# A change to a kernel

A Trainium2 kernel in Tile for eight cores. Each change is traced through the code before it is run; then its result is given, and at the end why.

## The inputs

From the reference program:

~~~python
D_MODEL = 1024
BATCH = 1
SEQ = 1024
DEPTH = 2
N_A = DEPTH // 2
N_B = DEPTH - N_A
HEAD_DIM = 64
N_HEADS = D_MODEL // HEAD_DIM
N_META = 16
BLOCK = 128
PAD = BLOCK - N_META
D_DECAY_LORA = max(32, int(round(1.8 * D_MODEL ** 0.5 / 32)) * 32)
D_AAA_LORA = max(32, int(round(1.8 * D_MODEL ** 0.5 / 32)) * 32)
D_MV_LORA = max(32, int(round(1.3 * D_MODEL ** 0.5 / 32)) * 32)
D_GATE_LORA = max(32, int(round(0.6 * D_MODEL ** 0.8 / 32)) * 32)
D_FF = int(math.ceil(8 * D_MODEL / 3 / 256)) * 256
CONV_WIDTH = 3
GN_EPS = 64e-5
RMS_EPS = 1e-6
kernel_name = "yoco_rwkv7_stickbreaking_hybrid"
~~~

The reference program's inputs, by name, type and shape, before any split over the cores:

~~~text
x: bfloat16 [1, 1024, 1024]
meta_tokens: bfloat16 [16, 1024]
norm_mix_g: bfloat16 [2, 1024]
norm_ffn_g: bfloat16 [2, 1024]
ffn_up: bfloat16 [2, 1024, 5632]
ffn_conv_w: bfloat16 [2, 3, 5632]
ffn_conv_b: bfloat16 [2, 5632]
ffn_down: bfloat16 [2, 2816, 1024]
rw_mix: bfloat16 [1, 6, 1024]
rw_wr: bfloat16 [1, 1024, 1024]
rw_wk: bfloat16 [1, 1024, 1024]
rw_wv: bfloat16 [1, 1024, 1024]
rw_wo: bfloat16 [1, 1024, 1024]
rw_w0: bfloat16 [1, 1024]
rw_w1: bfloat16 [1, 1024, 64]
rw_w2: bfloat16 [1, 64, 1024]
rw_a0: bfloat16 [1, 1024]
rw_a1: bfloat16 [1, 1024, 64]
rw_a2: bfloat16 [1, 64, 1024]
rw_g1: bfloat16 [1, 1024, 160]
rw_g2: bfloat16 [1, 160, 1024]
rw_kk: bfloat16 [1, 1024]
rw_ka: bfloat16 [1, 1024]
rw_rk: bfloat16 [1, 16, 64]
rw_lnx_g: bfloat16 [1, 1024]
rw_lnx_b: bfloat16 [1, 1024]
rw_v0: bfloat16 [0, 1024]
rw_v1: bfloat16 [0, 1024, 32]
rw_v2: bfloat16 [0, 32, 1024]
kv_norm_g: bfloat16 [1024]
sb_wk: bfloat16 [1024, 1024]
sb_wv: bfloat16 [1024, 1024]
sb_wq: bfloat16 [1, 1024, 1024]
sb_wo: bfloat16 [1, 1024, 1024]
final_norm_g: bfloat16 [1024]
~~~

## The kernel

This version passes the check below. Parts that the changes do not touch are left out, as marked.

~~~python
from contextlib import ExitStack
import numpy as np
import concourse.bass as bass
from concourse import mybir
from concourse.kernels.custom_comms.mesh import tile_mesh_alltoall_device
from concourse.libnrt import PhysicalAddress, get_dma_mask_from_physical, logical_to_physical_core_id
AF = mybir.ActivationFunctionType
OP = mybir.AluOpType
BF = mybir.dt.bfloat16
HF = mybir.dt.float16
F32 = mybir.dt.float32
G8 = [list(range(8))]
L, D, NM, T, NC_ = 1040, 1024, 16, 130, 8
E0 = T + 4
E1 = T + 2
FF, F2 = 2816, 5632
C = 64
NCH = 17
LP = NCH * C
NPAIR = 9
LN2 = float(np.log(2.0))
GN_EPS, RMS_EPS = 64e-5, 1e-6
def input_shard_spec():
    ax = ("core_a", "core_b", "hbm")
    return {
        "rw_kk": (None, ax),
        "rw_ka": (None, ax),
        "rw_rk": (None, ax, None),
        "rw_lnx_g": (None, ax),
        "rw_lnx_b": (None, ax),
    }
def _consts():
# ... lines 33 to 39 left out
    i64 = ((p % 64) == np.arange(64)[None, :]).astype(np.float32)
    nst = -(p > c).astype(np.float32)
    nstc = -(p <= c).astype(np.float32)
    am = (p < c).astype(np.float32)
    parts = dict(ident=ident, mask=np.concatenate([lt, le, lt, le, gt], 1), bones=bones, i64=i64, nst=nst, nstc=nstc, nbg=-30000.0 * (1.0 - am), neg=-np.ones((128, 128), np.float32))
    offs, cols, o = {}, [], 0
    for k, v in parts.items():
        offs[k] = (o, v.shape[1])
        cols.append(v)
        o += v.shape[1]
    return np.ascontiguousarray(np.concatenate(cols, 1).astype(np.float16)), offs
def kernel(tc, ins, outs):
    nc = tc.nc
    V, A, P, PE = nc.vector, nc.scalar, nc.gpsimd, nc.tensor
# ... lines 54 to 56 left out
    def evac(out, in_):
        flip[0] ^= 1
        if flip[0]:
            A.copy(out, in_)
        else:
            V.tensor_copy(out, in_)
# ... lines 63 to 66 left out
    with cpool as cp, wpool as wp:
        def slab_rows(w2d, k0, n=4, gate=None, gate_fn=None):
            t = wp.tile([128, 4, 1024], BF, name="slab", tag="slab")
            if gate is not None:
                (gate_fn or P.tensor_copy)(t[0:1, 0, 0:1], gate)
            nc.sync.dma_start(out=t[:, 0:n, :], in_=w2d[k0 * 128:(k0 + n) * 128, :].rearrange("(k p) n -> p k n", p=128))
            return t
        def slab_cols(w2d, c0, gate=None):
            t = wp.tile([128, 8, 512], BF, name="slabc", tag="slab")
            if gate is not None:
                P.tensor_copy(t[0:1, 0, 0:1], gate)
            nc.sync.dma_start(out=t[:], in_=w2d[:, c0:c0 + 512].rearrange("(k p) n -> p k n", p=128))
            return t
        def two(w2d, gate=None, gate_fn=None):
            return [slab_rows(w2d, 0, gate=gate, gate_fn=gate_fn), slab_rows(w2d, 4)]
        def ksl(slabs, kt, m):
            return slabs[kt // 4][:, kt % 4, m * 128:(m + 1) * 128]
        cst = cp.tile([128, cnp.shape[1]], HF, name="cst")
        A.dma_start(out=cst[:, 0:128], in_=cdram[:, 0:128])
        A.preload_act_table_set("natural_log_exp_and_others")
        def cc(name):
            o, n = coff[name]
            return cst[:, o:o + n]
        ident = cc("ident")
        identb = cp.tile([128, 128], BF, name="identb")
        V.tensor_copy(identb[:], ident)
        ones = cp.tile([128, 128], BF, name="ones")
        V.memset(ones[:], 1.0)
        mb = cp.tile([128, E0], BF, name="mb")
        V.memset(mb[:], 1.0)
        V.memset(mb[:, 0:2], 0.0)
        epsr = cp.tile([128, 1], F32, name="epsr")
        V.memset(epsr[:], RMS_EPS)
        epsg = cp.tile([128, 1], F32, name="epsg")
        V.memset(epsg[:], GN_EPS)
        bkk = cp.tile([128, 1], F32, name="bkk")
        V.memset(bkk[:], 10.0 * LN2)
        H = cp.tile([128, 8, E0], F32, name="H")
        VT = cp.tile([128, 112], F32, name="VT")
        CV = [cp.tile([128, 4, 44], F32, name=f"CV{i}") for i in range(2)]
        YG = cp.tile([128, 4 + LP], HF, name="YG")
# ... lines 108 to 111 left out
        for nme in "kvrg":
            rcv[nme] = rp.tile([128, LP], HF, name=f"r_{nme}")
            P.memset(rcv[nme][:, L:LP], 0.0)
        rwa = rp.tile([128, 2, LP], HF, name="r_wa")
# ... lines 116 to 118 left out
        AR = p1.tile([128, 2, LP], BF, name="AR")
        ARc = AR[:].rearrange("p a (c s) -> p a c s", s=C)
        PP = p1.tile([128, NCH, C + 1], F32, name="PP")
        aF = p1.tile([128, NCH, C], HF, name="aF")
        bt = p1.tile([128, NCH, C], BF, name="bt")
        kt = p1.tile([128, NCH, C], BF, name="kt")
        bh = p1.tile([128, NCH, C], HF, name="bh")
        kh = p1.tile([128, NCH, C], HF, name="kh")
        bvb = p1.tile([128, LP], HF, name="bvb")
        SS = p1.tile([128, NCH + 1, C], HF, name="SS")
# ... lines 129 to 133 left out
        ET = mybir.EngineType
        with tc.sbuf_pool(name="p0", bufs=1) as sp, tc.psum_pool(name="q0", bufs=8) as pp, tc.manual_schedule(engines={ET.PE, ET.Activation, ET.DVE, ET.SP}):
            def bank(dt=F32):
                return pp.tile([128, 512 if dt is F32 else 1024], dt, name="bk", tag="bk")
            xa = sp.tile([128, 1024], BF, name="xa")
            xm = sp.tile([22, 1024], BF, name="xm")
            offx = nc.s_assert_within(pid * T - 20 * s1, 0, 890, skip_runtime_bounds_check_because="core 0 starts at 0, core 7 at 890")
            xin = ins["x"][0]
            vA = sp.tile([64, 128], BF, name="vA")
            vB = p1.tile([32, 128], BF, name="vB")
            vC = sp.tile([5, 128], BF, name="vC")
# ... lines 145 to 149 left out
            w1t = sp.tile([128, 8, 64], BF, name="w1t")
            a1t = sp.tile([128, 8, 64], BF, name="a1t")
            g1t = sp.tile([128, 8, 160], BF, name="g1t")
            w2t = sp.tile([65, 1024], BF, name="w2t")
            a2t = sp.tile([65, 1024], BF, name="a2t")
# ... lines 155 to 160 left out
            def vec(t, nm, r0, n):
                nc.sync.dma_start(out=t[r0:r0 + n, :], in_=ins[nm][:].flatten().rearrange("(r p) -> r p", p=128))
# ... lines 163 to 175 left out
            vt = sp.tile([128, 64], F32, name="vt")
            vtb = sp.tile([128, 64], BF, name="vtb")
# ... lines 178 to 180 left out
            sq = sp.tile([128, 1024], BF, name="sq")
            ss = sp.tile([128, 2], F32, name="ss")
            V.memset(ss[:], 1.0)
            A.activation(sq[:], xa[:], AF.Square, accum_out=ss[:, 0:1])
            nm_ = sp.tile([22, 1024], HF, name="nm_")
            V.scalar_tensor_tensor(nm_[:], xm[:], 1.0, xm[:], OP.mult, OP.mult, accum_out=ss[0:22, 1:2])
            rs = sp.tile([128, 2], F32, name="rs")
            A.activation(rs[:], ss[:], AF.Ln, scale=1.0 / D, bias=epsr[:])
            A.activation(rs[:], rs[:], AF.Exp, scale=-0.5)
            na = sp.tile([128, 1024], HF, name="na")
            V.tensor_scalar(na[:], xa[:], rs[:, 0:1], None, OP.mult)
            V.tensor_scalar(nm_[:], xm[:], rs[0:22, 1:2], None, OP.mult)
            def vb(i, n, k=8):
                return vtb[:, i:i + k].unsqueeze(2).to_broadcast([128, k, n])
            xpn = sp.tile([128, 8, 154], HF, name="xpn")
            V.memset(xpn[:, :, 0:4], 0.0)
# ... lines 197 to 212 left out
            xpr = sp.tile([128, 8, 154], BF, name="xpr")
# ... lines 214 to 225 left out
            ng = sp.tile([128, 8, T], HF, name="ng")
            dx = sp.tile([128, 8, T], HF, name="dx")
            V.tensor_copy(ng[:], xpn[:, :, bass.ds(off + 4, T)])
            V.tensor_tensor(dx[:], xpn[:, :, bass.ds(off + 3, T)], ng[:], OP.subtract)
            def mix_tile():
                return sp.tile([128, 8, T], HF, name="mx", tag="mx", bufs=4)
            def mixed_v(i):
                m = mix_tile()
                for k in range(8):
                    V.scalar_tensor_tensor(m[:, k, :], dx[:, k, :], vt[:, 16 + 8 * i + k:17 + 8 * i + k], ng[:, k, :], OP.mult, OP.add)
                return m
            def mixed_a(i):
                m = mix_tile()
                for k in range(8):
                    A.activation(m[:, k, :], dx[:, k, :], AF.Copy, scale=vt[:, 16 + 8 * i + k:17 + 8 * i + k])
                V.tensor_tensor(m[:], m[:], ng[:], OP.add)
                return m
            def mixed_p(i):
                m = mix_tile()
                P.tensor_tensor(m[:], dx[:], vb(16 + 8 * i, T), OP.mult)
                P.tensor_tensor(m[:], m[:], ng[:], OP.add)
                return m
            sndt = [wp.tile([128, 4096], HF, name="slabh", tag="slab") for _ in range(2)]
            snd = {}
# ... lines 250 to 253 left out
            def a2a(nme):
                tile_mesh_alltoall_device(tc, by8(rcv[nme]), snd[nme], replica_groups=G8)
# ... lines 256 to 264 left out
            tw = sp.tile([65, T], HF, name="tw")
            ta = sp.tile([65, T], HF, name="ta")
# ... lines 267 to 271 left out
            for ia, (nme, w2, tt, sc) in enumerate((("w", w2t, tw, -0.5 * float(np.exp(-0.5))), ("a", a2t, ta, -0.5))):
                tmp = sp.tile([128, 8, T], F32, name="tmp", bufs=2)
                for g in range(3):
                    m0, n = 3 * g, min(3, 8 - 3 * g)
                    b = bank()
                    for j in range(n):
                        PE.matmul(b[:, j * T:(j + 1) * T], w2[:, (m0 + j) * 128:(m0 + j + 1) * 128], tt[:], start=True, stop=True)
                    A.activation(tmp[:, m0:m0 + n, :], b[:, 0:n * T].rearrange("p (m t) -> p m t", m=n), AF.Tanh, scale=0.5)
                V.tensor_scalar(swa[:, ia], tmp[:], sc, sc, OP.mult, OP.add)
            tile_mesh_alltoall_device(tc, rwa[:, :, 0:L].rearrange("p a (r t) -> p a r t", r=8), swa, "R P a S F -> S P a R F", replica_groups=G8)
            xg = mixed_a(5)
            def proj(dst, slabs, src, g0=0, g1=3):
                for g in range(g0, g1):
                    m0, n = 3 * g, min(3, 8 - 3 * g)
                    b = bank()
                    for j in range(n):
                        for k in range(8):
                            PE.matmul(b[:, j * T:(j + 1) * T], ksl(slabs, k, m0 + j), src[:, k, :], start=(k == 0), stop=(k == 7))
                    A.copy(dst[:, m0:m0 + n, :], b[:, 0:n * T].rearrange("p (m t) -> p m t", m=n))
# ... lines 291 to 303 left out
            gs = wp.tile([128, 4096], BF, name="slabg", tag="slab")
            g2a, g2b = gs[:, 0:1024], gs[0:32, 1024:2048]
            cvr = gs[0:88, 2048:2560].rearrange("p (l a t) -> p l a t", l=2, a=2)
            tg1 = p1.tile([128, T], HF, name="tg1")
            tg2 = p1.tile([32, T], HF, name="tg2")
            A.activation(tg1[:], b[:, 0:T], AF.Tanh, scale=0.5)
            A.activation(tg2[:], b2[0:32, 0:T], AF.Tanh, scale=0.5)
            wv = [slab_rows(ins["rw_wv"][0], 0, gate=tg2[0:1, 0:1], gate_fn=A.copy)]
            V.tensor_scalar(tg1[:], tg1[:], 0.5, 0.5, OP.mult, OP.add)
            V.tensor_scalar(tg2[:], tg2[:], 0.5, 0.5, OP.mult, OP.add)
            A.preload_act_table_set("natural_log_exp_and_others")
            proj(snd["r"], wr, xr, 0, 2)
# ... lines 316 to 328 left out
            cum = wp.tile([128, 2048], F32, name="slabf", tag="slab")[:, 0:LP]
            Pinv = wp.tile([128, 2048], F32, name="slabf", tag="slab")[:, 0:LP].rearrange("p (c s) -> p c s", s=C)
            rn = wp.tile([128, 2048], F32, name="slabf", tag="slab")[:, 0:LP]
            hb = wp.tile([128, 4096], HF, name="slabh", tag="slab")
# ... lines 333 to 335 left out
            cumc = cum.rearrange("p (c s) -> p c s", s=C)
            V.tensor_tensor_scan(cum, fl(kh), rwa[:, 0, :], 0.0, OP.mult, OP.add)
            A.activation(PP[:, :, 1:C + 1], cumc, AF.Exp)
            A.activation(Pinv, cumc, AF.Exp, scale=-1.0)
            k2 = wp.tile([128, 4096], HF, name="slabh", tag="slab")[:, 0:LP].rearrange("p (c s) -> p c s", s=C)
            k2f = k2.rearrange("p c s -> p (c s)")
            kam = sp.tile([128, 2], F32, name="kam")
            V.tensor_scalar(kam[:, 0:1], kav, -1.0, None, OP.mult)
            V.tensor_scalar(kam[:, 1:2], kav, -1.0, 1.0, OP.mult, OP.add)
            t1 = aF
            V.tensor_scalar(by8(fl(t1)), by8(rwa[:, 1, :]), kam[:, 0:1], kam[:, 1:2], OP.mult, OP.add)
            V.memset(k2[:, L // C, L % C:], 0.0)
            V.tensor_tensor(by8(k2f), by8(rcv["k"]), by8(fl(t1)), OP.mult)
            for o, n in pieces:
                b = bank()
                PE.matmul(b[:, 0:n], cc("bones"), fl(ksq)[:, o:o + n], start=True, stop=True)
                V.tensor_scalar(rn[:, o:o + n], b[:, 0:n], 1e-24, float(2.0 ** 20), OP.max, OP.mult)
            for sl in (slice(0, 512), slice(512, LP)):
                A.activation(rn[:, sl], rn[:, sl], AF.Ln)
                A.activation(rn[:, sl], rn[:, sl], AF.Exp, scale=-0.5, bias=bkk[:])
            def keys1(lo, hi):
                V.scalar_tensor_tensor(kknf[:, lo:hi], rcv["k"][:, lo:hi], kkv, rn[:, lo:hi], OP.mult, OP.mult)
                hl = min(hi, L)
                V.tensor_tensor(nbf[:, lo:hl], kknf[:, lo:hl], rwa[:, 1, lo:hl], OP.mult)
            def keys2(lo, hi):
                c0, c1 = lo // C, hi // C
                V.tensor_tensor(aF[:, c0:c1], kkn[:, c0:c1], PP[:, c0:c1, 0:C], OP.mult)
                A.copy(ARc[:, 0, c0:c1], aF[:, c0:c1])
                V.tensor_tensor(bt[:, c0:c1], nb[:, c0:c1], Pinv[:, c0:c1], OP.mult)
                V.tensor_tensor(kt[:, c0:c1], k2[:, c0:c1], Pinv[:, c0:c1], OP.mult)
            def keys3(lo, hi):
                c0, c1 = lo // C, hi // C
                V.tensor_tensor(ARc[:, 1, c0:c1], rv["r"][:, c0:c1], PP[:, c0:c1, 1:C + 1], OP.mult)
            def keys4(lo, hi):
                c0, c1 = lo // C, hi // C
                V.tensor_tensor(bh[:, c0:c1], nb[:, c0:c1], Ph[:, c0:c1], OP.mult)
                V.tensor_tensor(kh[:, c0:c1], k2[:, c0:c1], Ph[:, c0:c1], OP.mult)
# ... lines 373 to 377 left out
            for kh_ in range(2):
                for g in range(3):
                    m0, n = 3 * g, min(3, 8 - 3 * g)
                    for j in range(n):
                        for k in range(4 * kh_, 4 * kh_ + 4):
                            PE.matmul(bvs[g][:, j * T:(j + 1) * T], ksl(wv, k, m0 + j), xv[:, k, :], start=(k == 0 and j == 0), stop=(k == 7), skip_group_check=True)
                    if kh_:
                        A.copy(snd["v"][:, m0:m0 + n, :], bvs[g][:, 0:n * T].rearrange("p (m t) -> p m t", m=n))
            a2a("v")
            brk = p1.tile([128, 128], HF, name="brk")
            mones = p1.tile([128, 128], HF, name="mones")
            cen = p1.tile([128, 128], HF, name="cen")
            gl = p1.tile([128, LP], HF, name="gl")
            bog = p1.tile([128, LP], HF, name="bog")
            V.tensor_scalar(brk[:], cc("bones"), rkv, None, OP.mult)
            V.tensor_scalar(mones[:], cc("bones"), 1.0 / 64, None, OP.mult)
            V.scalar_tensor_tensor(cen[:], cc("bones"), -1.0 / 64, ident, OP.mult, OP.add)
            def gate():
                for g in range(3):
                    m0, n = 3 * g, min(3, 8 - 3 * g)
                    b = b1()
                    for j in range(n):
                        PE.matmul(b[:, j * T:(j + 1) * T], g2a[:, (m0 + j) * 128:(m0 + j + 1) * 128], tg1[:], start=True, stop=False)
                        PE.matmul(b[:, j * T:(j + 1) * T], g2b[:, (m0 + j) * 128:(m0 + j + 1) * 128], tg2[:], start=False, stop=True)
                    A.copy(snd["g"][:, m0:m0 + n, :], b[:, 0:n * T].rearrange("p (m t) -> p m t", m=n))
                    yield
                a2a("g")
                wo0.extend(two(ins["rw_wo"][0], rcv["g"][0:1, 0:1]))
                yield
# ... lines 407 to 429 left out
        with ExitStack():
# ... lines 431 to 433 left out
            with tc.sbuf_pool(name="p1b", bufs=5) as st, tc.psum_pool(name="q1b", bufs=8) as pp:
                def b1(dt=F32):
                    return pp.tile([128, 512 if dt is F32 else 1024], dt, name="b1", tag="b1")
                load = {"A": 0.0, "V": 0.0}
                def ev(out, in_, cols):
                    ca, cv = load["A"] + cols * 0.83 + 60, load["V"] + cols * 1.04 + 65
                    if ca <= cv:
                        load["A"] = ca
                        A.copy(out, in_)
                    else:
                        load["V"] = cv
                        V.tensor_copy(out, in_)
                def mm(out, l, r, start=False):
                    PE.matmul(out, l, r, start=start, stop=True, skip_group_check=True)
                hsl = [slice(64 * h, 64 * h + 64) for h in range(2)]
                def scan_chunk(c, QG):
                    j = c % 2
                    b = b1()
                    for h in range(2):
                        mm(b[hsl[h], 0:64], ident[hsl[h], hsl[h]], QG[hsl[h], j, 2, :], True)
                    for h in range(2):
                        mm(b[hsl[h], 0:64], QG[hsl[h], j, 0, :], SS[hsl[h], c, :])
                    V.scalar_tensor_tensor(SS[:, c + 1, :], SS[:, c, :], PP[:, c, C:C + 1], b[:, 0:64], OP.mult, OP.add)
                    load["V"] += 200
                fin = ((0, 512), (512, 384), (896, 192))
                def bonus(g):
                    o, n = fin[g]
                    bb = b1()
                    PE.matmul(bb[:, 0:n], brk[:], bvb[:, o:o + n], start=True, stop=True)
                    bo = st.tile([128, 512], HF, name="bo", bufs=1)
                    V.tensor_tensor(bo[:, 0:n], bb[:, 0:n], rcv["v"][:, o:o + n], OP.mult)
                    V.scalar_tensor_tensor(bog[:, o:o + n], bo[:, 0:n], lbv, rcv["g"][:, o:o + n], OP.add, OP.mult)
                    load["V"] += 2 * n
                    yield
                def finish(g, y):
                    o, n = fin[g]
                    yc = b1()
                    PE.matmul(yc[:, 0:n], cen[:], y[:, 0:n], start=True, stop=True)
                    y2 = st.tile([128, 512], BF, name="y2", bufs=2)
                    A.activation(y2[:, 0:n], yc[:, 0:n], AF.Square)
                    yg = st.tile([128, 512], HF, name="yg", bufs=2)
                    V.tensor_tensor(yg[:, 0:n], yc[:, 0:n], gl[:, o:o + n], OP.mult)
                    yield
                    va = b1()
                    PE.matmul(va[:, 0:n], mones[:], y2[:, 0:n], start=True, stop=True)
                    rs2 = st.tile([128, 512], F32, name="rs2", bufs=2)
                    A.activation(rs2[:, 0:n], va[:, 0:n], AF.Ln, bias=epsg[:])
                    rs3 = st.tile([128, 512], HF, name="rs3", bufs=2)
                    A.activation(rs3[:, 0:n], rs2[:, 0:n], AF.Exp, scale=-0.5)
                    yield
                    V.tensor_tensor(yg[:, 0:n], yg[:, 0:n], rs3[:, 0:n], OP.mult)
                    V.tensor_tensor(YG[:, 4 + o:4 + o + n], yg[:, 0:n], bog[:, o:o + n], OP.add)
                ys = [None] * 3
                def pair(p):
# ... lines 488 to 491 left out
                    MK = st.tile([128, 2, 5, 64], HF, name="MK", bufs=9)
                    for d in range(2):
                        b = b1()
                        bv = b[:, 0:320].rearrange("p (a t) -> p a t", a=5)
                        for o in (0, 2, 4):
                            for c in range(nch):
# ... lines 498 to 501 left out
                                else:
                                    mm(bv[hsl[c], 4, :], AR[hs, 0, tt], btf[hs, tt])
                        V.tensor_tensor(MK[0:n, d], bv[0:n], cc("mask")[0:n].rearrange("p (a t) -> p a t", a=5), OP.mult)
                    load["V"] += 800
                    yield
                    def np_tile():
                        b = b1()
                        return b[:, 0:384].rearrange("p (h a t) -> p h a t", h=2, a=3), st.tile([128, 2, 3, 64], HF, name="NP", bufs=14)
# ... lines 510 to 516 left out
                    for c in range(nch):
                        mm(bv[hsl[c], :, 2, :], ident[hsl[c], hsl[c]], cc("i64")[hsl[c]].unsqueeze(1).to_broadcast([64, 2, 64]))
                    ev(cur[0:n], bv[0:n], 384)
                    yield
                    for it in range(1, 5):
# ... lines 522 to 533 left out
                        if it == 3:
                            TM = st.tile([128, 2, 4, 64], HF, name="TM", bufs=6)
# ... lines 536 to 545 left out
                    TX = st.tile([128, 2, 2, 64], HF, name="TX", bufs=6)
                    UW = st.tile([128, 2, 128], HF, name="UW", bufs=6)
                    QG = st.tile([128, 2, 4, 64], HF, name="QG", bufs=8)
# ... lines 549 to 565 left out
                    for i in range(6):
                        if nch == 1 and i in (0, 2, 3):
                            continue
                        for d in range(2):
                            for c in range(nch):
                                hs, rs_ = hsl[c ^ d], hsl[c]
                                U, W = UW[rs_, d, 0:64], UW[rs_, d, 64:128]
# ... lines 573 to 584 left out
                def scan():
                    for c in range(NCH - 1):
                        while c // 2 not in qgs:
                            yield
                        scan_chunk(c, qgs[c // 2])
                        scanned[0] = c + 1
                        yield
                def post(p, n, nch, QG):
                    yield
                    g = 0 if p < 4 else 1 if p < 7 else 2
                    if ys[g] is None:
                        ys[g] = st.tile([128, 512], HF, name="ysb", bufs=3)
                    b = b1()
                    o = (p - (0, 4, 7)[g]) * 128
                    for j in range(nch):
# ... lines 600 to 602 left out
                        for h in range(2):
                            mm(b[hsl[h], 64 * j:64 * j + 64], SS[hsl[h], 2 * p + j, :], AR[hsl[h], 1, tt])
                    V.tensor_tensor(ys[g][:, o:o + n].rearrange("p (a t) -> p a t", t=64), b[:, 0:n].rearrange("p (a t) -> p a t", t=64), QG[:, 0:nch, 3, :], OP.add)
                    load["V"] += 200
                    if p in (3, 6, 8):
# ... lines 608 to 637 left out
        def a2a_tokens(sp, bank, src_ap, ne, name):
            wb = bank()
            for _ in range(9):
                PE.matmul(wb[:, 0:3 * ne], ones[:], src_ap[:, 0:3, :], start=True, stop=True)
            r = sp.tile([128, 8, ne], HF, name="rcv" + name)
            tile_mesh_alltoall_device(tc, r[:], src_ap, replica_groups=G8)
            return r
        def windows(buf, start, ne):
            a = buf[:, start:start + ne].unsqueeze(1).to_broadcast([128, 8, ne])
            return bass.AP(a.tensor, a.offset, [a.ap[0], [T, 8], [1, ne]])
        def add_proj(sp, bank, slabs, src, hv, ne):
            for g in range(3):
                m0, n = 3 * g, min(3, 8 - 3 * g)
                b = bank()
                for j in range(n):
                    for k in range(8):
                        PE.matmul(b[:, j * ne:(j + 1) * ne], ksl(slabs, k, m0 + j), src[:, k, :], start=(k == 0), stop=(k == 7))
                V.tensor_tensor(hv[:, m0:m0 + n, :], hv[:, m0:m0 + n, :], b[:, 0:n * ne].rearrange("p (m t) -> p m t", m=n), OP.add)
        def rstd(sp, bank, hv, ne, warm=0, keep=None, inv=None):
            b = bank()
            sq = sp.tile([128, 8, E0], BF, name="sqn")
# ... lines 659 to 663 left out
            for _ in range(warm):
                PE.matmul(wb[:, 0:3 * ne], ones[:], sq[:, 0:3, 0:ne], start=True, stop=True)
            r = keep if keep is not None else sp.tile([128, E0], F32, name="rstd")
            lg = inv if inv is not None else r
            A.activation(lg[:, 0:ne], b[:, 0:ne], AF.Ln, scale=1.0 / D, bias=epsr[:])
            A.activation(r[:, 0:ne], lg[:, 0:ne], AF.Exp, scale=-0.5)
            if inv is not None:
                A.activation(inv[:, 0:ne], lg[:, 0:ne], AF.Exp, scale=0.5)
            return r
        def prescaled(sp, hv, gi, ne, name):
            t = sp.tile([128, 8, ne], F32, name=name)
            for k in range(8):
                V.tensor_scalar(t[:, k, :], hv[:, k, :], VT[:, gi + k:gi + k + 1], None, OP.mult)
            return t
        def normed(out, hg, r, ne):
            for k in (0, 2, 4, 6):
                V.tensor_tensor(out[:, k:k + 2, :], hg[:, k:k + 2, :], r[:, 0:ne].unsqueeze(1).to_broadcast([128, 2, ne]), OP.mult)
        fw = {}
        def ffn_loads(lay, n0=0, n1=17, gate=None):
            up, dn = ins["ffn_up"][lay], ins["ffn_down"][lay]
            cb, dsl = fw.setdefault(lay, ({}, {}))
            for n, i in list(enumerate((0, 5, 6, "d0", 1, 7, "d1", 2, 8, "d2", 3, 9, "d3", 4, 10, "d4", "d5")))[n0:n1]:
                gt = gate if n < 10 else None
                if isinstance(i, int):
                    cb[i] = slab_cols(up, 512 * i, gt)
                else:
                    j = int(i[1])
                    dsl[j] = slab_rows(dn, 4 * j, min(4, 22 - 4 * j), gate=gt)
        def ffn(lay, hv, ne, mask, extra=None, idle=None):
# ... lines 693 to 698 left out
            with tc.sbuf_pool(name="ff", bufs=1) as sp, tc.psum_pool(name="fq", bufs=5) as pp, tc.manual_schedule(engines={mybir.EngineType.Activation, mybir.EngineType.Pool}):
                def bank():
                    return pp.tile([128, 512], F32, name="bk", tag="bk")
                hg = prescaled(sp, hv, 16 + 8 * lay, ne, "hg")
                hb = sp.tile([128, 8, ne], BF, name="hb")
# ... lines 704 to 716 left out
                hn = sp.tile([128, 8, ne], HF, name="hn")
                normed(hn, hg, r, ne)
                act = sp.tile([128, 22, no], HF, name="act")
                acc = [pp.tile([128, 512], F32, name=f"acc{i}", bufs=1) for i in range(3)]
                w = CV[lay]
                def conv(m):
                    if m in pre:
                        b = sp.tile([128, ne], F32, name=f"u{m}")
# ... lines 725 to 729 left out
                    t = sp.tile([128, no], F32, name="cv", bufs=8)
                    A.activation(t[:], b[:, 2:ne], AF.Identity, scale=w[:, 2, m:m + 1], bias=w[:, 3, m:m + 1])
                    V.scalar_tensor_tensor(t[:], b[:, 1:ne - 1], w[:, 1, m:m + 1], t[:], OP.mult, OP.add)
                    V.scalar_tensor_tensor(t[:], b[:, 0:no], w[:, 0, m:m + 1], t[:], OP.mult, OP.add)
                    return t
                def gated(i, tg, tv):
                    sg = sp.tile([128, no], F32, name="sg", bufs=4)
                    A.activation(sg[:], tg[:], AF.Silu)
                    V.tensor_tensor(act[:, i, :], sg[:], tv[:], OP.mult)
                def down(i):
                    for m in range(8):
                        PE.matmul(acc[m // 3][:, (m % 3) * no:(m % 3) * no + no], dsl[i // 4][:, i % 4, m * 128:(m + 1) * 128], act[:, i, :], start=(i == 0 and m % 3 == 0), stop=(i == 21), skip_group_check=True)
                hist = []
                for i in range(22):
# ... lines 744 to 757 left out
                for g in range(3):
                    n = min(3, 8 - 3 * g)
                    V.tensor_tensor(ho[:, 3 * g:3 * g + n, :], ho[:, 3 * g:3 * g + n, :], acc[g][:, 0:n * no].rearrange("p (m t) -> p m t", m=n), OP.add)
            return ho
        with tc.sbuf_pool(name="w0", bufs=1) as sp, tc.psum_pool(name="w0q", bufs=4) as pp:
            bank = lambda: pp.tile([128, 512], F32, name="bk", tag="bk")
            yr = a2a_tokens(sp, bank, windows(YG, 0, E0), E0, "y")
            add_proj(sp, bank, wo0, yr, H, E0)
        _d=nc.dram_tensor('dbg_H1',[128, 8, 134],F32,kind='Internal')
# ... lines 767 to 769 left out
        rkq = rp.tile([128, 2, L], HF, name="r1_kq")
        rcv = {"v": rp.tile([128, L], HF, name="r1_v"), "k": rkq[:, 0, :], "q": rkq[:, 1, :]}
        OG = rp.tile([128, 2 + L], HF, name="OG")
        V.memset(OG[:, 0:2], 0.0)
        rlast = rp.tile([128, E0], F32, name="rlast")
        rinv = rp.tile([128, E0], F32, name="rinv")
        skq = rp.tile([128, 2, 8, T], HF, name="skq")
        s1v = rp.tile([128, 8, T], HF, name="s1v")
# ... lines 778 to 780 left out
        def load_qkv():
            for n, w in (("k", ins["sb_wk"]), ("q", ins["sb_wq"][0]), ("v", ins["sb_wv"])):
                wsb[n] = []
                for i in range(2):
                    t = wp2.tile([128, 4, 1024], BF, name=f"w2_{n}{i}")
                    P.tensor_copy(t[0:1, 0, 0:1], H[0:1, 7, 0:1])
                    nc.sync.dma_start(out=t[:], in_=w[i * 512:(i + 1) * 512, :].rearrange("(k p) n -> p k n", p=128))
                    wsb[n].append(t)
        h2 = ffn(0, H, E0, None, load_qkv)
        wo1 = two(ins["sb_wo"][0])
        _d=nc.dram_tensor('dbg_H2',[128, 8, 132],F32,kind='Internal')
        nc.gpsimd.dma_start(out=_d[:],in_=h2)
        with tc.sbuf_pool(name="qk", bufs=1) as sp, tc.psum_pool(name="qkp", bufs=7) as pp, tc.manual_schedule(engines={mybir.EngineType.Activation}):
            bank = lambda: pp.tile([128, 512], F32, name="bk", tag="bk")
            ho = h2[:, :, 2:E1]
            xkv = sp.tile([128, 8, T], HF, name="xkv")
            xq = sp.tile([128, 8, T], HF, name="xq")
# ... lines 798 to 802 left out
            rr = sp.tile([128, T], F32, name="rr")
            V.tensor_tensor(rr[:], r[:, 0:T], rinv[:, 4:4 + T], OP.mult)
            for nme, src in (("k", xkv), ("q", xq), ("v", xkv)):
# ... lines 806 to 809 left out
                for k, g in todo:
                    m0, n = gs[g]
                    for j in range(n):
                        PE.matmul(bs[g][:, j * T:(j + 1) * T], ksl(wsb[nme], k, m0 + j), src[:, k, :], start=(k == 0 and j == 0), stop=(k == 7), skip_group_check=True)
                for (m0, n), b in zip(gs, bs):
                    bv = b[:, 0:n * T].rearrange("p (m t) -> p m t", m=n)
# ... lines 816 to 823 left out
        hsl = [slice(64 * h, 64 * h + 64) for h in range(2)]
        nkb = 9
        tail0 = 1024
        tn = L - tail0
        lead = {g: (q0 + qn - 1) // 128 for g, (q0, qn) in enumerate(groups)}
        def mm(out, l, r, start=False):
            PE.matmul(out, l, r, start=start, stop=True, skip_group_check=True)
        with tc.sbuf_pool(name="at", bufs=1) as sp, tc.manual_schedule(engines={mybir.EngineType.Activation, mybir.EngineType.PE, mybir.EngineType.DVE, mybir.EngineType.Pool}):
            vtok = sp.tile([128, 9, 128], HF, name="vtok")
            units = {}
            zer = sp.tile([128, 512], HF, name="zer")
            V.memset(zer[:], 0.0)
            with tc.psum_pool(name="atp", bufs=3) as pp:
                ssum = sp.tile([128, 2, nkb - 1, tn], HF, name="ssum")
                tails = {}
                Dv, es, ex = {}, {}, {}
                def prefix(g, kb):
                    q0, qn = groups[g]
                    qs, n, ls, sb_ = units[g, kb]
                    first = kb == lead[g]
                    for h in range(2):
                        mm(Dv[g][:, h, qs - q0:qn], cc("nst"), sb_[:, h, :], first and (h == 0 or g < 2))
                def exponent(g, kb):
                    q0, qn = groups[g]
                    qs, n, ls, sb_ = units[g, kb]
                    es[g, kb] = e = sp.tile([128, 2, 384], F32, name="e", bufs=6)
                    V.tensor_tensor(e[:, :, 0:n], Dv[g][:, :, qs - q0:qn], ls, OP.subtract)
                def advance(g, kb):
                    q0, qn = groups[g]
                    qs, n, ls, sb_ = units[g, kb]
                    if kb > 0:
                        for h in range(2):
                            mm(Dv[g][:, h, qs - q0:qn], cc("nstc"), sb_[:, h, :])
                        prefix(g, kb - 1)
                def weights(g, kb):
                    n = units[g, kb][1]
                    ex[g, kb] = wt = sp.tile([128, 2, 384], HF, name="wt", bufs=4)
                    A.activation(wt[:, :, 0:n], es.pop((g, kb))[:, :, 0:n], AF.Exp)
                def unit(i, parts):
                    z = pp.tile([128, 2, 512], F32, name="z2")
                    off, cols = 0, []
                    for part in parts:
                        if part == "tail":
                            for h in range(2):
                                mm(z[:, h, off + 8 * tn:off + nkb * tn], zer[:, 0:128], zer[:, 0:tn], True)
                            for kb in range(nkb):
                                kn = min(128, L - 128 * kb)
                                for h in range(2):
                                    mm(z[0:kn, h, off + kb * tn:off + (kb + 1) * tn], rcv["k"][hsl[h], 128 * kb:128 * kb + kn], rcv["q"][hsl[h], tail0:L], kb == 0)
                            for h in range(2):
                                mm(z[0:tn, h, off + 8 * tn:off + nkb * tn], ident[0:tn, 0:tn], cc("nbg")[0:tn, 0:tn])
                            n = nkb * tn
                        else:
                            g, kb = part
# ... lines 878 to 880 left out
                            for h in range(2):
                                mm(z[:, h, off:off + n], rcv["k"][hsl[h], 128 * kb:128 * kb + 128], rcv["q"][hsl[h], qs:qs + n], True)
                            if 128 * kb >= q0:
                                for h in range(2):
                                    mm(z[:, h, off:off + 128], ident, cc("nbg"))
                        cols.append((part, off, n))
                        off += n
                    ls = sp.tile([128, 2, off], HF, name=f"ls{i}")
                    sb_ = sp.tile([128, 2, off], HF, name=f"sb{i}")
                    s32 = sp.tile([128, 2, 512], F32, name="s32", bufs=4)
                    A.activation(s32[:, :, 0:off], z[:, :, 0:off], AF.Softplus)
                    V.tensor_tensor(ls[:], s32[:, :, 0:off], z[:, :, 0:off], OP.subtract)
                    P.tensor_copy(sb_[:], s32[:, :, 0:off])
                    for part, o, n in cols:
                        if part == "tail":
                            tails["ls"], tails["sb"] = ls[:, :, o:o + n], sb_[:, :, o:o + n].rearrange("p h (k t) -> p h k t", t=tn)
                        else:
                            g, kb = part
                            units[part] = (max(groups[g][0], 128 * kb), n, ls[:, :, o:o + n], sb_[:, :, o:o + n])
                def vt(b, g):
                    ks = range(8 * g, min(9, 8 * g + 8))
                    for k in ks:
                        n = min(128, L - 128 * k)
                        PE.transpose(b[0:n, (k % 8) * 128:(k % 8) * 128 + 128], rcv["v"][:, 128 * k:128 * k + n], ident)
                    n = 128 if g == 0 else 16
                    A.copy(vtok[0:n, ks[0]:ks[-1] + 1, :], b[0:n, 0:128 * len(ks)].rearrange("p (k c) -> p k c", c=128))
                order = [[(2, 6), (2, 5)], [(1, 3)], [(2, 7), (1, 5), "tail"], [(2, 4), (2, 3)], [(1, 4), (2, 2)], [(1, 2)], [(0, 2), (0, 1)], [(1, 1)], [(2, 1), (2, 0)], [(1, 0)], [(0, 0)]]
                ld = 3
                for i, parts in enumerate(order):
                    unit(i, parts)
                    if i == 0:
                        vb_ = [pp.tile([128, 1024], HF, name=f"vb{g}", bufs=1) for g in range(2)]
                        idle = vb_[1]
                    if i == 3:
                        vt(vb_[0], 0)
                        vt(vb_[1], 1)
                        wm = pp.tile([128, 512], F32, name="vb1", bufs=1)
                        Dv[2] = pp.tile([128, 2, 256], F32, name="vb0", bufs=1)
                    if i == 4:
                        prefix(2, 7)
                    if i in (7, 9):
                        advance(2, 7 if i == 7 else 6)
                    if i in (5, 7, 9):
                        exponent(2, 7 - (i - 5) // 2)
                    if i > 4:
                        for _ in range(1 if i < 10 else 5):
                            mm(wm[:], zer[:, 0:128], zer[:], True)
                    for _ in range(2):
                        if i > 0 and ld < 8:
                            ffn_loads(1, ld, ld + 1, rcv["v"][0:1, 0:1])
                            ld += 1
                sv, lst = tails["sb"], tails["ls"]
                P.memset(ssum[:, :, nkb - 2, :], 0.0)
                P.tensor_copy(ssum[0:tn, :, nkb - 2, :], sv[0:tn, :, nkb - 1, :])
                for kb in range(nkb - 3, -1, -1):
                    P.tensor_tensor(ssum[:, :, kb, :], ssum[:, :, kb + 1, :], sv[:, :, kb + 1, :], OP.add)
                A.preload_act_table_set("natural_log_exp_and_others")
                Dv[1] = pp.tile([128, 2, 512], F32, name="z2")
                Dv[0] = pp.tile([128, 2, 512], F32, name="z2")
                O2 = pp.tile([128, 2, 512], F32, name="z2")
                OO = [pp.tile([128, 512], F32, name="vb1", bufs=1), O2[:, 0, :]]
                DT = O2[:, 1, :]
                begun = set()
                def output(g, kb):
                    q0, qn = groups[g]
                    qs, n, ls, sb_ = units[g, kb]
                    c0 = qs - q0
                    wt = ex.pop((g, kb))
                    if g < 2:
                        for h in range(2):
                            mm(OO[g][hsl[h], c0:qn], vtok[:, kb, hsl[h]], wt[:, h, 0:n], (g, h) not in begun)
                            begun.add((g, h))
                    else:
                        for i in range(c0 // 128, 2):
                            for h in range(2):
                                mm(OO[i][hsl[h], 384:512], vtok[:, kb, hsl[h]], wt[:, h, 128 * i - c0:128 * i - c0 + 128], (i, h) not in begun)
                                begun.add((i, h))
                def tail1():
                    dv = DT[:, 0:2 * nkb * tn].rearrange("p (h k t) -> p h k t", h=2, t=tn)
                    mm(dv[:, :, 0:nkb - 1, :], cc("nst"), sv[:, :, 0:nkb - 1, :], True)
                    mm(dv[:, :, nkb - 1, :], cc("nst")[0:tn, :], sv[0:tn, :, nkb - 1, :])
                    mm(dv[:, :, 0:nkb - 1, :], cc("neg"), ssum[:])
                def tail15():
                    et = sp.tile([128, 2, nkb * tn], F32, name="et")
                    V.tensor_tensor(et[:], DT[:, 0:2 * nkb * tn].rearrange("p (h k) -> p h k", h=2), lst, OP.subtract)
                    wtt = sp.tile([128, 2, nkb, tn], HF, name="wtt")
                    A.activation(wtt[:], et[:].rearrange("p h (k t) -> p h k t", t=tn), AF.Exp)
                    return wtt
                def tail2(wtt):
                    o = DT[:, 320:320 + 2 * tn].rearrange("p (h t) -> p h t", h=2)
                    for kb in range(nkb):
                        kn = min(128, L - 128 * kb)
                        mm(o, vtok[0:kn, kb, :], wtt[0:kn, :, kb, :])
                    for h in range(2):
                        A.copy(OG[hsl[h], 2 + tail0:2 + L], o[hsl[h], h, :])
                early = [(2, 7), (2, 6), (2, 5)]
                seq = [(1, 5), (2, 4), (1, 4), (0, 2), (1, 3), (2, 3), (0, 1), (1, 2), (2, 2), "t", (0, 0), (1, 1), (2, 1), (1, 0), (2, 0)]
                advance(2, 5)
                prefix(1, lead[1])
                for st in early:
                    weights(*st)
                late = list(early)
                for st in seq:
                    if st == (1, 4):
                        prefix(0, lead[0])
                    if st == (1, 2):
                        tail1()
                    if st == "t":
                        wtt = tail15()
                    else:
                        exponent(*st)
                        advance(*st)
                        weights(*st)
                        late.append(st)
                    for _ in range(2 if len(late) > 2 else 1):
                        if len(late) > 1:
                            output(*late.pop(0))
                    if st == (1, 0):
                        tail2(wtt)
                for st in late:
                    output(*st)
                q1, n1 = groups[1]
                V.tensor_copy(OG[:, 2 + q1:2 + q1 + n1], OO[1][:, 0:n1])
                A.copy(OG[:, 2:2 + n1], OO[0][:, 0:n1])
                q2 = groups[2][0]
                for i in range(2):
                    (V.tensor_copy if i else A.copy)(OG[:, 2 + q2 + 128 * i:130 + q2 + 128 * i], OO[i][:, 384:512])
        _d=nc.dram_tensor('dbg_OG',[128, 1040],BF,kind='Internal')
        nc.gpsimd.dma_start(out=_d[:],in_=OG[:,2:2+L])
        with tc.sbuf_pool(name="w1", bufs=1) as sp, tc.psum_pool(name="w1q", bufs=4) as pp:
            bank = lambda: pp.tile([128, 512], F32, name="bk", tag="bk")
            orr = a2a_tokens(sp, bank, windows(OG, 0, E1), E1, "o")
            ffn_loads(1, 8, 17, orr[0:1, 0, 0:1])
            add_proj(sp, bank, wo1, orr, h2, E1)
        rstack.close()
        _d=nc.dram_tensor('dbg_H3',[128, 8, 132],F32,kind='Internal')
        nc.gpsimd.dma_start(out=_d[:],in_=h2)
        mb1 = cp.tile([128, E1], BF, name="mb1")
        V.tensor_copy(mb1[:], mb[:, bass.ds(2 * s1, E1)])
        gpc = tc.sbuf_pool(name="gather", bufs=1)
        gp = gpc.__enter__()
        ga = [gp.tile([65, 8, 2, 256], BF, name=f"ga{i}") for i in range(4)]
        h4 = ffn(1, h2, E1, mb1[:], idle=lambda: [P.memset(t[:], 0.0) for t in ga])
        with tc.sbuf_pool(name="fin", bufs=1) as sp, tc.psum_pool(name="finq", bufs=6) as pp:
            bank = lambda dt=F32: pp.tile([128, 512 if dt is F32 else 1024], dt, name="bk", tag="bk")
            gh = sp.tile([128, 8, T], BF, name="gh")
# ... lines 1027 to 1029 left out
            sq = sp.tile([128, 8, T], BF, name="sqf")
            rb = bank()
            for k0, k1 in ((0, 3), (3, 6), (6, 8)):
                A.activation(sq[:, k0:k1, :], h4[:, k0:k1, :], AF.Square)
                for k in range(k0, k1):
                    for t in range(2):
                        PE.matmul(rb[0:65, t:t + 1], sq[:, k, 65 * t:65 * t + 65], ones[:, 0:1], start=(k == 0 and t == 0), stop=(k == 7), skip_group_check=True)
            for k in range(8):
                for t in range(2):
                    PE.transpose(bt[k // 2][0:65, t * 256 + (k % 2) * 128:t * 256 + (k % 2) * 128 + 128], gh[:, k, 65 * t:65 * t + 65], identb[:])
            rt = sp.tile([65, 2], F32, name="rt")
            A.activation(rt[:], rb[0:65, 0:2], AF.Ln, scale=1.0 / D, bias=epsr[0:65])
            A.activation(rt[:], rt[:], AF.Exp, scale=-0.5)
            om = [sp.tile([65, 2, 256], BF, name=f"om{i}") for i in range(4)]
            for i in range(4):
# ... lines 1045 to 1074 left out
~~~

## The check

Each version is built for the chip and then run in the instruction-level simulator with its race detector on. The run must end, and the outputs must be finite and agree with the reference within bounds. A version can fail by a data race, a semaphore race, a deadlock, NaN or inf, wrong values, a read of memory that it has not written, or a refusal by the build. The simulator fills memory that was never written with NaN and refuses most reads of bytes that still belong to an earlier tile. Tile gives a tile its slot at its first write; tiles of one tag take their slots in the order in which the code first writes them, while other ready work may be reordered; a deadlock over slots is found when the kernel is built.

## Change 1, to the kernel above

~~~diff
--- before.py
+++ after.py
@@ -918,24 +918,34 @@
                         Dv[2] = pp.tile([128, 2, 256], F32, name="vb0", bufs=1)
                     if i == 4:
                         prefix(2, 7)
+                    if i == 7:
+                        sv, lst = tails["sb"], tails["ls"]
+                        P.memset(ssum[:, :, nkb - 2, :], 0.0)
+                        P.tensor_copy(ssum[0:tn, :, nkb - 2, :], sv[0:tn, :, nkb - 1, :])
+                        for kb in range(nkb - 3, -1, -1):
+                            P.tensor_tensor(ssum[:, :, kb, :], ssum[:, :, kb + 1, :], sv[:, :, kb + 1, :], OP.add)
                     if i in (7, 9):
                         advance(2, 7 if i == 7 else 6)
                     if i in (5, 7, 9):
                         exponent(2, 7 - (i - 5) // 2)
-                    if i > 4:
-                        for _ in range(1 if i < 10 else 5):
-                            mm(wm[:], zer[:, 0:128], zer[:], True)
+                    if i == 9:
+                        dv = wm[:, 0:2 * nkb * tn].rearrange("p (h k t) -> p h k t", h=2, t=tn)
+                        mm(dv[:, :, 0:nkb - 1, :], cc("nst"), sv[:, :, 0:nkb - 1, :], True)
+                        mm(dv[:, :, nkb - 1, :], cc("nst")[0:tn, :], sv[0:tn, :, nkb - 1, :])
+                        mm(dv[:, :, 0:nkb - 1, :], cc("neg"), ssum[:])
+                        et = sp.tile([128, 2, nkb * tn], F32, name="et")
+                        V.tensor_tensor(et[:], wm[:, 0:2 * nkb * tn].rearrange("p (h k) -> p h k", h=2), lst, OP.subtract)
+                    elif i == 10:
+                        Dv[1] = pp.tile([128, 2, 512], F32, name="z2")
+                        for _ in range(5):
+                            mm(Dv[1][:, 0, :], zer[:, 0:128], zer[:], True)
+                    elif i > 4:
+                        mm(wm[:], zer[:, 0:128], zer[:], True)
                     for _ in range(2):
                         if i > 0 and ld < 8:
                             ffn_loads(1, ld, ld + 1, rcv["v"][0:1, 0:1])
                             ld += 1
-                sv, lst = tails["sb"], tails["ls"]
-                P.memset(ssum[:, :, nkb - 2, :], 0.0)
-                P.tensor_copy(ssum[0:tn, :, nkb - 2, :], sv[0:tn, :, nkb - 1, :])
-                for kb in range(nkb - 3, -1, -1):
-                    P.tensor_tensor(ssum[:, :, kb, :], ssum[:, :, kb + 1, :], sv[:, :, kb + 1, :], OP.add)
                 A.preload_act_table_set("natural_log_exp_and_others")
-                Dv[1] = pp.tile([128, 2, 512], F32, name="z2")
                 Dv[0] = pp.tile([128, 2, 512], F32, name="z2")
                 O2 = pp.tile([128, 2, 512], F32, name="z2")
                 OO = [pp.tile([128, 512], F32, name="vb1", bufs=1), O2[:, 0, :]]
@@ -955,17 +965,6 @@
                             for h in range(2):
                                 mm(OO[i][hsl[h], 384:512], vtok[:, kb, hsl[h]], wt[:, h, 128 * i - c0:128 * i - c0 + 128], (i, h) not in begun)
                                 begun.add((i, h))
-                def tail1():
-                    dv = DT[:, 0:2 * nkb * tn].rearrange("p (h k t) -> p h k t", h=2, t=tn)
-                    mm(dv[:, :, 0:nkb - 1, :], cc("nst"), sv[:, :, 0:nkb - 1, :], True)
-                    mm(dv[:, :, nkb - 1, :], cc("nst")[0:tn, :], sv[0:tn, :, nkb - 1, :])
-                    mm(dv[:, :, 0:nkb - 1, :], cc("neg"), ssum[:])
-                def tail15():
-                    et = sp.tile([128, 2, nkb * tn], F32, name="et")
-                    V.tensor_tensor(et[:], DT[:, 0:2 * nkb * tn].rearrange("p (h k) -> p h k", h=2), lst, OP.subtract)
-                    wtt = sp.tile([128, 2, nkb, tn], HF, name="wtt")
-                    A.activation(wtt[:], et[:].rearrange("p h (k t) -> p h k t", t=tn), AF.Exp)
-                    return wtt
                 def tail2(wtt):
                     o = DT[:, 320:320 + 2 * tn].rearrange("p (h t) -> p h t", h=2)
                     for kb in range(nkb):
@@ -983,10 +982,9 @@
                 for st in seq:
                     if st == (1, 4):
                         prefix(0, lead[0])
-                    if st == (1, 2):
-                        tail1()
                     if st == "t":
-                        wtt = tail15()
+                        wtt = sp.tile([128, 2, nkb, tn], HF, name="wtt")
+                        A.activation(wtt[:], et[:].rearrange("p h (k t) -> p h k t", t=tn), AF.Exp)
                     else:
                         exponent(*st)
                         advance(*st)
~~~

### Trace

1. The diff, in order.
- Loop, `i == 7`: `sv, lst`, the `P.memset` of `ssum`, the `P.tensor_copy` and the seven adds move here from after the loop.
- Loop, `i == 9`: the three `tail1` matmuls move here, into `wm` (tag `vb1`) instead of `DT`; the `et` subtract follows on VectorE.
- Loop, `i == 10`: `Dv[1]` (tag `z2`) is created here, and five dummy matmuls go to `Dv[1][:, 0, :]`.
- Dummies to `wm` remain for i = 5 to 8, one each.
- After the loop: the old `ssum` block and the old `Dv[1]` line are gone.
- `tail1` and `tail15` and the call of `tail1` at `(1, 2)` are gone; at `"t"`, `wtt` is made from `et`. `tail2` and `DT = O2[:, 1, :]` stay.

2. The moved `ssum` chain. `tails` is filled by `unit(2, ...)`, whose parts contain `"tail"`, so at i = 7 the names exist. `tails["sb"]` is written by `P.tensor_copy(sb_[:], ...)` on GpSimd at i = 2. Sizes: `tn = 1040 - 1024 = 16`, `nkb = 9`. The memset fills `ssum[:, :, 7, :]`, the copy puts rows 0:16 of block 8 there, and kb runs 6, 5, ..., 0, each reading `kb + 1`, which was just written. All operands are SBUF tiles, legal for GpSimd. Does inner `kb` clobber something? The loop uses `i` and `parts`; `unit` and `prefix` have their own `kb`. Nothing is read before it is written.

3. The tail matmuls at i = 9. `wm` is one bank of 512 fp32 columns; the tail view takes 2·9·16 = 288. The first matmul writes blocks 0 to 7 of both heads (256 columns) with `start=True`. That clears the bank's written bits, so the second, block 8 with K = 16 and no start, overwrites. The third adds `neg` times `ssum` onto blocks 0 to 7. The dummies of i = 5 to 8 leave nothing behind, because of that clear. The view that `et` reads covers just these 288 columns, and its one PSUM input is legal. `lst` comes from unit 2. This part is sound.

4. The lifetime of `wm`. `OO[0]` is a new tile of tag `vb1` with `bufs=1`. Its first write is in `output`, after the loop, and it waits for the release of `wm`, whose last reader is the `et` subtract at i = 9. VectorE and TensorE both meet that subtract before any `output`, so could the slot wait close a cycle? No: the subtract needs only the i = 9 matmuls, unit 2 and the earlier VectorE work, none of which waits on `OO[0]`.

5. `Dv[1]` at i = 10. Tag `z2` has three slots of two banks each; units 0 to 10 take eleven tiles. The twelfth tile needs the slot of unit 8, released after that unit's Softplus and subtract, both issued earlier. Its dummies start bank h = 0 with zeros. Later `prefix(1, lead[1])` has `first` true and g < 2, so both heads use `start=True`. The leads used, `(2, 7)`, `(1, 5)` and `(0, 2)`, together with the 384-column copies, give groups of 384, 384 and 256 queries. `prefix(1, 5)` writes columns 256:384, and later `advance` calls reach further left onto cleared bits. No slot cycle appears.

6. What the removed `tail1` also did for `DT`. The remaining lines are `o = DT[:, 320:320 + 2 * tn]...` and, for kb = 0 to 8, `mm(o, vtok[0:kn, kb, :], wtt[0:kn, :, kb, :])`. `mm` has `start=False` by default, so all nine trips lack a start. Before the change, the first matmul of `tail1` had `start=True` in this very bank; it cleared the bits of columns 320:352, and trip kb = 0 overwrote them. Does any other start reach this bank now? `O2[:, 1, :]` is the second 2 KiB bank of the tile. `OO[1] = O2[:, 0, :]` is the first bank, and the starts of `output` go to `OO[i]` only. The Trainium skill's PSUM page says that a start clears only the bank holding its output. Hence no start reaches `DT`.

7. The bits in columns 320:352 at kb = 0. First writes of `z2` after the loop body: `Dv[1]` at i = 10; then, in the first step of `seq`, `late` has four entries and `output(2, 7)` writes `OO[1][..., 384:512]`, so `O2` comes next; `Dv[0]` follows at `prefix(0, lead[0])`. `O2` thus follows unit 9 in rotation. Unit 9 is `(1, 0)`: 384 columns at offset 0 with start, h = 1 in the second bank, setting bits on 0:384. If the slot were another's, unit 10 `(0, 0)` also sets 0:384, and unit 8 sets 256:512 with its last part `(2, 0)`. Columns 320:352 are covered in every case.

8. The consequence. By that PSUM page, a matmul without the clear accumulates where the bit is set. Trip kb = 0 adds its product to a leftover score `k·q` of an earlier unit; trips 1 to 8 add more. Only the 32 columns 320:352 matter: `A.copy(OG[hsl[h], 2 + tail0:2 + L], o[hsl[h], h, :])` takes them to the last 16 tokens. They pass through the `a2a_tokens` exchange, `add_proj` and layer 1 into the outputs. The leftover is a raw score, finite, since Softplus read it earlier, and is not small beside a weighted mean of values.

9. The form of the failure. The stale data enters through accumulation in PSUM, not as a named operand of an instruction; the same PSUM page says that such a mistake gives wrong numbers and no error. The simulator follows the written bits, so it would add the old scores. Its refusal of bytes of an earlier tile could catch this internal read instead; the printed lines do not settle whether it covers accumulation.

10. Remaining places. `wtt` at `"t"` reads `et`, written at i = 9, before its first use; the Exp follows the table preload as before. `tail2` runs at `(1, 0)`, after `"t"`. The slot order on `vb1` closes as in step 4.

11. Weighing. The moved `ssum`, `wm` and `Dv[1]` work holds. The certain fault, on every schedule, is `tail2` accumulating in `DT` with no start left for that bank. The forecast is finite but wrong values for the last 16 tokens, with a refused stale read as the second possibility.

Verdict before the run: it gives wrong values (chance of passing: 4 in 100).

### Result

The version read memory that it had not written, or went out of bounds.

~~~text
concourse.bass_interp.WorkerFailure: Worker process crashed during simulation: 1 (exit code 1), 2 (exit code 1), 3 (exit code 1), 4 (exit code 1), 5 (exit code 1), 6 (exit code 1), 7 (exit code 1), 8 (exit code 1)
Worker 1 raised RuntimeError: Attempt to read data for psum tensor z2_3932 (id: 264) accessed memory that's potentially conflicting with
- z2_3893 (line 863, id: 260)
(The other workers' errors are in this exception's `raised`, and on stderr.)
~~~

## Trying a fix

Steps 6 to 8 found this fault. Counting instructions and tiles from unit 9's `z` makes that tile `z2_3893` (line 863) and `O2` `z2_3932`: the unstarted `tail2` matmul at kb = 0 adds onto unit 9's bytes in `DT`. It needs its own start.

~~~diff
--- before.py
+++ after.py
@@ -970,5 +970,5 @@
                     for kb in range(nkb):
                         kn = min(128, L - 128 * kb)
-                        mm(o, vtok[0:kn, kb, :], wtt[0:kn, :, kb, :])
+                        mm(o, vtok[0:kn, kb, :], wtt[0:kn, :, kb, :], kb == 0)
                     for h in range(2):
                         A.copy(OG[hsl[h], 2 + tail0:2 + L], o[hsl[h], h, :])
~~~

The start at kb = 0 clears the bits of the second bank of `O2` and overwrites all 32 columns on 128 partitions; the eight later trips accumulate. Nothing else now uses that bank, and `OO[1]` lies in the first one, so no partial sum is lost. Tiles, slots and instruction counts stay the same. The remaining risk is a second fault hidden in the moved `wm` or `Dv[1]` work, which recounts as sound. Chance of passing: 93 in 100.

The patched version passed the check.

The pass confirms that the missing start at kb = 0 was the fault and that no second one lay behind it in the check; the patched version was not run on a chip. The count that ties the tile names to unit 9 and `O2` assumes one number per tile and per instruction, and that the left-out lines 878 to 880 make neither; no run tested either assumption. The patch cures the fault and gives up no overlap and no part of the change. No other printed place needs mending.

## Why change 1 failed

The rule that decides the case comes from the Trainium skill's PSUM page: a matmul without `first_mm` adds where the bit is set. Adding reads the destination, and the refusal of another tile's bytes is the check's own. In the passing kernel the start of the first `tail1` matmul cleared the whole `DT` bank, columns 320:352 included. By the same page a chip would add the old scores silently (not run).

The trace in hindsight. The cause was reached in steps 6 to 8, but the failure class was ranked wrongly. Step 9 said that the stale data enters "not as a named operand of an instruction" and left open whether the refusal covers accumulation; step 11 then put wrong values first. Accumulating is a read of the destination, and the stated check refuses most reads of bytes that still belong to an earlier tile, this one included. Step 7 had already established that those bytes were an earlier unit's, with the bits set, so the refusal followed before any value could be compared.

Step 9 also carried over that such a mistake "gives wrong numbers and no error", which the PSUM page says of the chip, not of the simulator. The two do not disagree. The pass of the patched version bears out steps 2 to 5 and 10 as far as the check reaches: the moved `ssum`, `wm` and `Dv[1]` work needed no mending.

To carry over. When a change moves a start matmul out of a PSUM bank, look for every remaining matmul in that bank that relied on its clear, even in columns the moved one never wrote. In this check such an accumulation onto a reused slot is met first as a refused read of the earlier tile, while the chip would add the old data.
